# Decoder block with S5 scan, attention and convolutional gated feed-forward network

A Trainium2 kernel in Tile, and a series of changes to it. Each change is traced through the code, then its result is given.

Weights arrive as 118 units of [128, 1024] on the sync queue, three ahead, and `split_hi` and `split_lo` (`split_cols` for the first two) cut each into a high and a low F32R part on ScalarE and VectorE. `mm3` forms a product from three matmuls into each bank of a two-bank `big` tile of PSUM, and an evacuation function multiplies in the RMS scale `RS` or adds a residual. `tick` advances a segment counter, runs the events that `later` queued for that segment, and takes steps from the generator `side_work`, which interleaves the S5 scan and then attention with the projections. Activations live in the 45 slots of `heap`, and scoped pools (`xin`, `ssm`, `attn`, `mix`, `ffn`) hold the working tiles of each phase. Tile supplies the semaphores and slot waits, and `tc.manual_schedule()` is entered for the whole body.

## The inputs

The reference program's inputs, by name, type and shape:

~~~text
x_prompt: float32 [1, 512, 1024]
x_sample: float32 [8, 16, 1024]
state_ssm_re: float32 [1, 8, 32, 64]
state_ssm_im: float32 [1, 8, 32, 64]
cache_attn_k: float32 [1, 8, 512, 8, 64]
cache_attn_v: float32 [1, 8, 512, 8, 64]
cache_conv: float32 [1, 8, 2, 2816]
g_mix: float32 [1, 1024]
w_in: float32 [1, 1024, 4096]
ssm_lambda_re: float32 [1, 32, 64]
ssm_lambda_im: float32 [1, 32, 64]
ssm_log_dt: float32 [1, 32]
ssm_b_re: float32 [1, 32, 64, 16]
ssm_b_im: float32 [1, 32, 64, 16]
ssm_c_re: float32 [1, 32, 16, 64]
ssm_c_im: float32 [1, 32, 16, 64]
ssm_d: float32 [1, 32, 16]
w_ssm_glu: float32 [1, 512, 2048]
attn_rel_bias: float32 [1, 8, 257]
w_attn_up: float32 [1, 512, 1024]
w_o: float32 [1, 1024, 1024]
g_ffn: float32 [1, 1024]
w_up: float32 [1, 1024, 5632]
conv_w: float32 [1, 3, 2816]
conv_b: float32 [1, 2816]
w_down: float32 [1, 2816, 1024]
g_final: float32 [1024]
~~~

## The kernel

This version passes the check below. Parts that the changes do not touch are left out, as marked.

~~~python
import numpy as np
import concourse.bass as bass
import concourse.bacc as bacc
import concourse.tile as tile
from concourse import mybir
from concourse.bass_utils import run_bass_kernel_spmd
from contextlib import ExitStack
F32 = mybir.dt.float32
F32R = mybir.dt.float32r
I32 = mybir.dt.int32
AF = mybir.ActivationFunctionType
OP = mybir.AluOpType
PSUM = bass.MemoryType.PSUM
DRAM = bass.MemoryType.DRAM
T, NS, TS = 640, 8, 16
HT = 320
D, DFF = 1024, 2816
KD, KF = 8, 22
NC_ = 80
NEG = -1e30
EPS = 1e-6
MAGIC = 12582912.0
PARTS = (8, 8, 6)
SEG_A = 384
U_U, U_V, U_K, U_Q, U_GS, U_GA = 0, 4, 8, 12, 16, 24
U_GLU, U_UP, U_O, U_F = 32, 40, 44, 52
N_UNITS = 118
C_GM, C_GF, C_GO, C_CW, C_CB = 0, 8, 16, 24, 90
N_VEC = 112
def body(nc, tc, d, ctx):
    E = ctx.enter_context
    const = E(tc.tile_pool(name="const", bufs=1))
    wp = E(tc.tile_pool(name="wp", bufs=2))
    heap = E(tc.tile_pool(name="heap", bufs=45))
    psb = E(tc.tile_pool(name="psb", bufs=2, space=PSUM))
    pss = E(tc.tile_pool(name="pss", bufs=1, space=PSUM))
    dram = E(tc.tile_pool(name="dram", bufs=1, space=DRAM))
    E(tc.manual_schedule())
    V, A, G, PE, S = nc.vector, nc.scalar, nc.gpsimd, nc.tensor, nc.sync
    uid = [0]
    def nm(s):
        uid[0] += 1
        return f"{s}{uid[0]}"
    def ht(dt=F32, w=T):
        return heap.tile([128, w], dt, tag="T", name=nm("h"))
    def bigps():
        return psb.tile([128, 2, 512], F32, tag="big", name=nm("pb"))
    def smps(tag):
        return pss.tile([128, 512], F32, tag=tag, name=nm(tag))
    def two(t):
        return t.rearrange("p (h t) -> p h t", h=2)
    def vcol(c):
        return vec[:, c:c + 1]
    ident = const.tile([128, 128], F32, name="ident")
    ones = const.tile([128, 128], F32, name="ones")
    vec = const.tile([128, N_VEC], F32, name="vec")
    hist = const.tile([128, KF, NS, 2], F32, name="hist")
    RS = const.tile([128, T], F32, name="RS")
    rst = const.tile([128, 8], F32, name="rst")
    nc.scalar.dma_start(vec, d["vec"])
    G.memset(ones, 1.0)
    G.memset(ident, 0.0)
    G.affine_select(out=ident, in_=ident, pattern=[[-1, 128]], compare_op=OP.not_equal, fill=1.0,
                    base=0, channel_multiplier=1)
    raws, pairs = {}, {}
    def load(u):
        if u < N_UNITS:
            raws[u] = wp.tile([128, 1024], F32, tag="wr", bufs=3, name=nm("wr"))
            S.dma_start(raws[u], d["w"][u])
    res_pool = [None]
    def split_hi(u):
        if u < N_UNITS:
            if res_pool[0] is not None and u < N_UNITS - 2:
                hi = res_pool[0].tile([128, 1024], F32R, tag="rh", name=nm("rh"))
                lo = res_pool[0].tile([128, 1024], F32R, tag="rl", name=nm("rl"))
            else:
                hi = wp.tile([128, 1024], F32R, tag="wh", name=nm("wh"))
                lo = wp.tile([128, 1024], F32R, tag="wl", name=nm("wl"))
            pairs[u] = (hi, lo)
            A.activation(hi, raws[u], AF.Copy)
    def split_lo(u):
        if u < N_UNITS:
            hi, lo = pairs[u]
            V.tensor_tensor(lo, raws[u], hi.bitcast(F32), op=OP.subtract)
    def mm(ps, lhs, rhs, start, stop):
        PE.matmul(ps, lhs, rhs, start=start, stop=stop)
    def mm3(ps, u, b, x, start, stop):
        hi, lo = (z[:, b * 128:b * 128 + 128] for z in pairs[u])
        xh, xl = x
        hs = (slice(0, HT), slice(HT, T))
        for h in range(2):
            mm(ps[:, h, :HT], hi, xh[:, hs[h]], start, False)
        for h in range(2):
            mm(ps[:, h, :HT], hi, xl[:, hs[h]], False, False)
        for h in range(2):
            mm(ps[:, h, :HT], lo, xh[:, hs[h]], False, stop)
    clock = [0]
    events = {}
    def later(n, fn):
        events.setdefault(clock[0] + n, []).append(fn)
    side = [None, 0.0, 1.0]
    def tick():
        while clock[0] in events:
            for fn in events.pop(clock[0]):
                fn()
        if side[0] is not None:
            side[1] += side[2]
            while side[1] >= 1.0 and side[0] is not None:
                side[1] -= 1.0
                if next(side[0], "end") == "end":
                    side[0] = None
        clock[0] += 1
    def slot(u, segs):
        later(0, lambda: load(u + 3))
        later(0, lambda: split_hi(u + 1))
        later(2, lambda: split_lo(u + 1))
        for s in segs:
            tick()
            s()
    def split_into(dst, src, scale, d_hi, d_lo):
        hi, lo = dst
        def f_hi():
            if scale is None:
                A.activation(hi, src, AF.Copy)
            else:
                A.activation(hi, src, AF.Copy, scale=scale)
        def f_lo():
            if scale is None:
                V.tensor_tensor(lo, src, hi.bitcast(F32), op=OP.subtract)
            else:
                V.scalar_tensor_tensor(lo, src, scale, hi.bitcast(F32), op0=OP.mult, op1=OP.subtract)
        later(d_hi, f_hi)
        later(d_lo, f_lo)
    def pair(pool=None):
        if pool is None:
            return (ht(F32R), ht(F32R))
        return tuple(pool.tile([128, T], F32R, tag="ce", name=nm("ce"), bufs=4) for _ in range(2))
    def stat_steps(pool, accs, out, col, n, tags):
        p1 = smps(tags[0])
        v = pool.tile([128, 5], F32, tag="sv", name=nm("sv"), bufs=2)
        r = pool.tile([128, 5], F32, tag="sr", name=nm("sr"), bufs=2)
        y = rst[:, col:col + n]
        def s0():
            for t in range(n):
                for i, a in enumerate(accs):
                    mm(p1[:, 2 * t:2 * t + 2], a[:, t * 128:t * 128 + 128], ones[:, 0:2], i == 0,
                       i == len(accs) - 1)
            V.tensor_scalar(v[:, :n], p1[:, 0:2 * n:2], 1.0 / D, EPS, op0=OP.mult, op1=OP.add)
            A.activation(r[:, :n], v[:, :n], AF.Sqrt)
        def s1():
            V.reciprocal(y, r[:, :n])
            V.tensor_tensor(r[:, :n], y, y, op=OP.mult)
            V.tensor_tensor(r[:, :n], r[:, :n], v[:, :n], op=OP.mult)
            V.tensor_scalar(r[:, :n], r[:, :n], -0.5, 1.5, op0=OP.mult, op1=OP.add)
            V.tensor_tensor(y, y, r[:, :n], op=OP.mult)
        def s2():
            for i in range(0, n, 4):
                p2 = smps(tags[1 + i // 4])
                m = min(4, n - i)
                for t in range(m):
                    c = col + i + t
                    mm(p2[:, t * 128:t * 128 + 128], rst[:, c:c + 1].to_broadcast([128, 128]), ident,
                       True, True)
                A.activation(out[:, i * 128:(i + m) * 128], p2[:, 0:m * 128], AF.Copy)
        return s0, s1, s2
    usc = [dram.tile([128, 8 * NC_], F32, name=f"us{f}") for f in range(4)]
    ysc = [dram.tile([128, 8 * NC_], F32, name=f"ys{f}") for f in range(4)]
    Ut = []
    def shuffled(t):
        return (t.rearrange("(j h) (g c) -> j h g c", j=8, g=8).rearrange("j h g c -> (h g) j c"))
    def scan_order(t):
        p = t.rearrange("p (j c) -> p c j", j=8)
        s = t.rearrange("p (j c) -> p j c", j=8)[:, :, 0:16].rearrange("p j (i n) -> p n i j", i=2)
        return p[:, 16:80, :], s
    def cj(a):
        return a.rearrange("p (c j) -> p c j", j=8)
    def nij(a):
        return a.rearrange("p (n i j) -> p n i j", n=8, i=2)
    def u_evac(f, ps):
        ev = ht()
        pv, sv = scan_order(ev)
        V.tensor_tensor(pv[:, 0:40, :], cj(ps[:, 0, 0:320]), cj(RS[:, 0:320]), op=OP.mult)
        V.tensor_tensor(pv[:, 40:64, :], cj(ps[:, 1, 0:192]), cj(RS[:, 320:512]), op=OP.mult)
        V.tensor_tensor(sv, nij(ps[:, 1, 192:320]), nij(RS[:, 512:640]), op=OP.mult)
        G.dma_start(shuffled(usc[f]), ev.rearrange("p (j c) -> p j c", j=8))
        u = ht()
        G.dma_start(u, usc[f])
        Ut.append(u.rearrange("p (g c) -> p g c", g=8))
    def paced(ops, budget):
        acc = 0.0
        for cost, fn in ops:
            if acc and acc + cost > budget:
                yield
                acc = 0.0
            acc += cost
            fn()
        yield
    def s5():
        st = ExitStack()
        sp = st.enter_context(tc.tile_pool(name="ssm", bufs=1))
        ops = []
        def rec(cost, f, *a, **k):
            ops.append((cost, lambda: f(*a, **k)))
        def small(n=16, dt=F32):
            return sp.tile([128, n], dt, name=nm("sm"))
        lam = sp.tile([128, 3, 16], F32, name="lam")
        bm = sp.tile([128, 2, 16, 16], F32, name="bm")
        cm = sp.tile([128, 2, 16, 16], F32, name="cm")
        SV = sp.tile([128, 2, 16, 89], F32, name="SV")
# ... lines 210 to 216 left out
        def mul(o, a, b, c=C0):
            rec(c, V.tensor_tensor, o, a, b, op=OP.mult)
        def add(o, a, b, c=C0):
            rec(c, V.tensor_tensor, o, a, b, op=OP.add)
        def sub(o, a, b, c=C0):
            rec(c, V.tensor_tensor, o, a, b, op=OP.subtract)
        def ts(o, i, s1, s2, op0, op1=None):
            if op1 is None:
                rec(C0, V.tensor_scalar, o, i, s1, None, op0=op0)
            else:
                rec(C0, V.tensor_scalar, o, i, s1, s2, op0=op0, op1=op1)
        def stt(o, a, s, b, op0, op1, c=C0):
            rec(c, V.scalar_tensor_tensor, o, a, s, b, op0=op0, op1=op1)
# ... lines 230 to 284 left out
        PW = sp.tile([128, 2, 9, 16], F32, name="PW")
# ... lines 286 to 290 left out
        tq = sp.tile([128, 4, 16], F32, name="tq")
# ... lines 292 to 303 left out
        PR = sp.tile([128, 2, 16, 8], F32, name="PR")
        PF = sp.tile([128, 2, 16, 8], F32, name="PF")
        L4 = sp.tile([128, 4, 2, 2, 16], F32, name="L4")
# ... lines 307 to 326 left out
        Bc = sp.tile([128, 2, 16], F32, name="Bc")
# ... lines 328 to 339 left out
        for c in range(2):
            mul(Bc[:, c, :], Bc[:, c, :], iv)
        def cmul(o_re, o_im, a, b, t, cost, neg_im=False):
            mul(t, a[1], b[1], cost)
            mul(o_re, a[0], b[0], cost)
            sub(o_re, o_re, t, cost)
            mul(t, a[0], b[1], cost)
            mul(o_im, a[1], b[0], cost)
            if neg_im:
                f = "p a b c -> p (a b c)"
                stt(o_im.rearrange(f), o_im.rearrange(f), -1.0, t.rearrange(f), OP.mult, OP.subtract, cost)
            else:
                add(o_im, o_im, t, cost)
        bb = sp.tile([128, 2, 16, 16], F32, name="bb")
        tb = sp.tile([128, 512], F32, tag="tb", name=nm("tb"), bufs=2)
        cmul(bb[:, 0], bb[:, 1], [bm[:, c] for c in range(2)],
             [Bc[:, c, :, None].to_broadcast([128, 16, 16]) for c in range(2)],
             tb[:, 0:256].rearrange("p (a b) -> p a b", a=16), 0.33)
        Cb = [ht(F32, 512).rearrange("p (g x) -> p g x", g=16) for c in range(2)]
        for c in range(2):
            rec(0, G.memset, Cb[c], 0.0)
            for g2 in range(2):
                s = slice(g2 * 64, g2 * 64 + 64)
                rec(0, A.activation, Cb[c][s, :, g2 * 16:g2 * 16 + 16], cm[s, c], AF.Copy, scale=(1.0, -1.0)[c])
        rec(C0, V.memset, SV[:, :, :, 16:17], 0.0)
        yield from paced(ops, 0.6)
        print("prep", clock[0])
        T0p = smps("sP")
        w1s, wts = {}, {}
        def w1_ops(q):
            del ops[:]
            w1 = sp.tile([128, 2, 4, 8, 16], F32, tag="w", name=nm("w1"), bufs=3)
            tb = sp.tile([128, 512], F32, tag="tb", name=nm("tb"), bufs=2)
            g4 = slice(4 * q, 4 * q + 4)
            cmul(w1[:, 0], w1[:, 1],
                 [PR[:, c, g4, :, None].to_broadcast([128, 4, 8, 16]) for c in range(2)],
                 [bb[:, c, g4, None, :].to_broadcast([128, 4, 8, 16]) for c in range(2)],
                 tb.rearrange("p (a b c) -> p a b c", a=4, b=8), 0.6)
            w1s[q] = w1.rearrange("p c g j h -> p c g (j h)")
            return list(ops)
        def tr(q, c):
            if c == 0:
                wts[q] = sp.tile([128, 2, 4, 128], F32, tag="wt", name=nm("wt"), bufs=2)
            ps = smps("sT")
            for g in range(4):
                PE.transpose(ps[:, g * 128:(g + 1) * 128], w1s[q][:, c, g, :], ident)
            A.activation(wts[q][:, c].rearrange("p g x -> p (g x)"), ps, AF.Copy)
        def resp(q):
            for c in range(2):
                for g in range(4):
                    PE.matmul(T0p[32 * g:32 * g + 32, q * 128:q * 128 + 128], Cb[c][:, 4 * q + g, :],
                              w1s[q][:, c, g, :], start=(c == 0), stop=(c == 1), tile_position=(0, 32 * g))
        def vin(q, gg):
            ps = smps("sS")
            pv = ps[:, 0:320].rearrange("p (g c s) -> p g c s", g=2, c=2)
            for g in range(2):
                gl = 2 * gg + g
                for c in range(2):
                    for g2 in range(2):
                        mm(pv[g2 * 64:g2 * 64 + 64, g, c, :], wts[q][:, c, gl, g2 * 64:g2 * 64 + 64],
                           Ut[q][:, 2 * gl + g2, :], True, True)
            o = SV.rearrange("p c g s -> p g c s")[:, 4 * q + 2 * gg:4 * q + 2 * gg + 2]
            A.activation(o[:, :, :, 17:81], pv[:, :, :, 16:80], AF.Copy)
            A.activation(o[:, :, :, 8:16], pv[:, :, :, 0:8], AF.Copy)
            A.activation(o[:, :, :, 81:89], pv[:, :, :, 8:16], AF.Copy)
        def thunks(*fs):
            return [(0.25, f) for f in fs]
        seq = w1_ops(0)
        for q in range(4):
            w = w1_ops(q + 1) if q < 3 else []
            post = thunks(lambda q=q: tr(q, 0), lambda q=q: tr(q, 1), lambda q=q: resp(q),
                          lambda q=q: vin(q, 0), lambda q=q: vin(q, 1))
            seq += [x for pr in zip(post, w) for x in pr] + w[5:] + post[len(w):]
        yield from paced(seq, 0.9)
        print("V", clock[0])
        T0 = ht(F32, 512)
        kts, w2s = {}, {}
        T0t = ht(F32, 512)
        def t0():
            ps = smps("sT")
            for q in range(4):
                PE.transpose(ps[:, q * 128:q * 128 + 128], T0t[:, q * 128:q * 128 + 128], ident)
            V.tensor_tensor(T0, ps, dd, op=OP.add)
        def shift(q):
            ks = sp.tile([128, 8, 8, 16], F32, tag="ks", name=nm("ks"), bufs=2)
            G.memset(ks, 0.0)
            for j in range(8):
                G.dma_start(ks[0:16 * (j + 1), j].rearrange("p g h -> p (g h)"),
                            T0[16 * (7 - j):128, q * 128:q * 128 + 128])
            kts[q] = ks
        def kt(q):
            k = sp.tile([128, 8, 8, 16], F32, tag="wt", name=nm("KT"), bufs=2)
            A.activation(k.rearrange("p g j h -> p j g h"), kts[q], AF.Copy)
            kts[q] = k.rearrange("p g j h -> p g (j h)")
        def w2_ops(q):
            del ops[:]
            w2 = sp.tile([128, 2, 4, 8, 16], F32, tag="w", name=nm("w2"), bufs=3)
            tb = sp.tile([128, 512], F32, tag="tb", name=nm("tb"), bufs=2)
            g4 = slice(4 * q, 4 * q + 4)
            cmul(w2[:, 0], w2[:, 1],
                 [PF[:, c, g4, :, None].to_broadcast([128, 4, 8, 16]) for c in range(2)],
                 [cm[:, c, g4, None, :].to_broadcast([128, 4, 8, 16]) for c in range(2)],
                 tb.rearrange("p (a b c) -> p a b c", a=4, b=8), 0.6, neg_im=True)
            w2s[q] = w2.rearrange("p c g j h -> p c g (j h)")
            return list(ops)
# ... lines 445 to 450 left out
        shift(1)
        yield from paced(w2_ops(0), 0.7)
        def comb(dst, src, n, stride, lv):
            res = []
            if n > 16:
                return (comb(dst, src, 16, stride, lv)
                        + comb(dst + 16 * stride, src + 16 * stride, n - 16, stride, lv))
            o = SV[:, :, :, dst:dst + (n - 1) * stride + 1:stride]
            p = [t_[:, 0:32 * n].rearrange("p (y g n) -> p y g n", y=2, g=16) for t_ in (scr[0], scr[1])]
            for x in range(2):
                i = SV[:, x:x + 1, :, src:src + (n - 1) * stride + 1:stride].to_broadcast([128, 2, 16, n])
                l = L4[:, lv, x, :, :, None].to_broadcast([128, 2, 16, n])
                res.append((0.09 + n * 0.033, lambda x=x, i=i, l=l: V.tensor_tensor(p[x], i, l, op=OP.mult)))
            for x in range(2):
                res.append((0.19 + n * 0.033, lambda x=x: V.tensor_tensor(o, o, p[x], op=OP.add)))
            return res
        seq = []
        c0 = 17
        for lv in range(3):
            q = 1 << lv
            seq += comb(c0 + 2 * q - 1, c0 + q - 1, 32 // q, 2 * q, lv)
        for c in range(15, 64, 8):
            seq += comb(c0 + c, c0 + c - 8, 1, 1, 3)
        for lv in (2, 1, 0):
            q = 1 << lv
            seq += comb(c0 + 3 * q - 1, c0 + 2 * q - 1, 32 // q - 1, 2 * q, lv)
        seq += comb(8, 0, 8, 1, 0)
        seq += comb(81, 8, 8, 1, 0)
        w = w2_ops(1)
        print("w2", clock[0])
        yield from paced(seq, 0.6)
        print("scan", clock[0])
        yield from paced(w, 0.6)
        kt(0)
        G.dma_start(d["o_s"], SV[:, :, :, 80:89])
        yos = {}
        def yout(q, gg):
            if gg == 0:
                yos[q] = ht()
            ps = smps(("sS", "sX")[gg])
            for g in range(4):
                s = slice(gg * 64, gg * 64 + 64)
                o = ps[:, g * 80:(g + 1) * 80]
                mm(o, kts[q][:, 2 * g + gg, :], Ut[q][:, 2 * g + gg, :], True, False)
                for c in range(2):
                    mm(o, w2s[q][s, c, g, :], SV[s, c, 4 * q + g, 0:80], False, c == 1)
            A.activation(yos[q].rearrange("p (g a c) -> p g a c", g=4, a=2)[:, :, gg, :],
                         ps[:, 0:320].rearrange("p (g c) -> p g c", g=4), AF.Copy)
        for q in range(4):
            w = w2_ops(q + 2) if q < 2 else []
            post = thunks(lambda q=q: yout(q, 0), lambda q=q: yout(q, 1))
            if q < 2:
                post[1:1] = thunks(lambda q=q: shift(q + 2))
            if q < 3:
                post += thunks(lambda q=q: kt(q + 1))
            yield from paced([x for pr in zip(post, w) for x in pr] + w[len(post):] + post[len(w):], 0.7)
            G.dma_start(ysc[q], yos[q])
        st.close()
    vt_, qT, kT, yh, att = [], [], [], [], []
    def attention():
        st = ExitStack()
        ap_ = st.enter_context(tc.tile_pool(name="attn", bufs=2))
# ... lines 513 to 515 left out
        def evac(o, i):
            cnt[0] += 1
            if cnt[0] % 2:
                A.activation(o, i, AF.Copy)
            else:
                V.tensor_copy(o, i)
        QB = ap_.tile([128, 4, NS, 2, TS], F32, name="QB", bufs=1)
# ... lines 523 to 528 left out
        def exps(sb, w, mx):
            V.tensor_scalar(mx[:, 2:3], mx[:, 1:2], -1.0, None, op0=OP.mult)
            e = ap_.tile([128, T], F32, tag="e", name=nm("e"), bufs=4)
            A.activation(e[:, :w], sb[:, :w], AF.Exp, bias=mx[:, 2:3], accum_out=mx[:, 3:4])
            return e
        def tiles():
            sb = ap_.tile([128, T], F32, tag="sb", name=nm("sb"))
            mx = ap_.tile([128, 8], F32, tag="mx", name=nm("mx"), bufs=6)
            return sb, mx
        def at(t, fn):
            plan.setdefault(t, []).append(fn)
        po = [None]
        pbs, kvs, sbs = {}, {}, {}
        def load_pb(h):
            if h < 8:
                pbs[h] = ap_.tile([128, 512], F32, tag="pb", name=nm("pb"))
                S.dma_start(pbs[h], d["pbias"][h])
        def prompt(t0, h, t):
# ... lines 547 to 550 left out
            def a():
                sc = smps("sS")
                mm(sc[:, :w], qT[hp][s, 128 * t:128 * t + 128], kT[hp][s, 0:w], True, True)
                sb, mx = tiles()
                V.tensor_tensor_reduce(sb[:, :w], sc[:, :w], pbs[h][:, 512 - w:512], 1.0, -3.0e38,
                                       op0=OP.add, op1=OP.max, accum_out=mx[:, 1:2])
                m["e"], m["mx"] = exps(sb, w, mx), mx
            def n():
                e, mx = m["e"], m["mx"]
                V.reciprocal(mx[:, 4:5], mx[:, 3:4])
                V.tensor_scalar(e[:, :w], e[:, :w], mx[:, 4:5], None, op0=OP.mult)
            def b():
                e = m["e"]
                pt = smps("sT")
                for k in range(t + 1):
                    PE.transpose(pt[:, k * 128:k * 128 + 128], e[:, k * 128:k * 128 + 128], ident)
                m["eT"] = ap_.tile([128, 512], F32, tag="eT", name=nm("eT"), bufs=3)
                evac(m["eT"][:, :w], pt[:, :w])
            def c():
                if h2 == 0 and t == 0:
                    po[0] = smps("sP")
                for k in range(t + 1):
                    mm(po[0][s, 128 * t:128 * t + 128], vt_[k][:, h * 64:h * 64 + 64],
                       m["eT"][:, k * 128:k * 128 + 128], k == 0, k == t)
                if h2 == 1 and t == 3:
                    evac(att[hp][:, 0:512], po[0])
# ... lines 577 to 580 left out
        def load_kv(hp, g4):
            if g4 == 0:
                sbs[hp] = ap_.tile([128, 576], F32, tag="sbias", name=nm("sbias"), bufs=1)
                S.dma_start(sbs[hp], d["sbias"][hp])
            kc, vc = [], []
            for i in range(2):
                k = ap_.tile([128, 2, 512], F32, tag="kc", name=nm("kc"), bufs=3)
                S.dma_start(k, d["kc"][hp, g4, :, 2 * i:2 * i + 2])
                kc.append(k)
            for i in range(2):
                v = ap_.tile([128, 2, 4, 128], F32, tag="vc", name=nm("vc"), bufs=4)
# ... lines 592 to 594 left out
        def sample(t0, hp, g4):
# ... lines 596 to 612 left out
            def b():
                e, sx = m["e"], m["sx"]
                V.reciprocal(m["mx"][:, 4:5], m["mx"][:, 3:4])
                pt = smps("sT")
                for k in range(4):
                    PE.transpose(pt[:, k * 128:k * 128 + 128], e[:, k * 128:k * 128 + 128], ident)
                PE.transpose(sx[0:64, 64:192], e[:, 512:576], ident)
                m["eT"] = ap_.tile([128, 512], F32, tag="eT", name=nm("eT"), bufs=3)
                evac(m["eT"], pt)
                m["eN"] = ap_.tile([128, 128], F32, tag="eN", name=nm("eN"))
                V.tensor_copy(m["eN"][gs, :], sx[0:64, 64:192])
            def c():
# ... lines 625 to 634 left out
                m["on"] = ap_.tile([128, 128], F32, tag="on", name=nm("on"))
                V.tensor_scalar(m["on"], sx[:, 192:320], m["mx"][:, 4:5], None, op0=OP.mult)
            def e_():
                sx = m["sx"]
                PE.transpose(sx[:, 320:448], m["on"], ident)
                for h2 in range(2):
                    s = slice(64 * h2, 64 * h2 + 64)
                    evac(att[hp][s, cols].rearrange("p (n i) -> p n i", n=4),
                         sx[s, 320:448].rearrange("p (n a i) -> p n a i", n=4, a=2)[:, :, h2, :])
# ... lines 644 to 661 left out
        def load_y():
            if len(ys) < 4:
                y = ap_.tile([128, T], F32, tag="sb", name=nm("y"))
                S.dma_start(y.rearrange("p (j c) -> p j c", j=8), shuffled(ysc[len(ys)]))
                ys.append(y)
        for t in range(t0 + 15):
            for fn in plan.get(t, []):
                fn()
            if t == t0 + 2:
                load_y()
                load_y()
            yield
        for f in range(4):
            pv, sv = scan_order(ys[f])
            g = ap_.tile([128, T], F32, tag="e", name=nm("g"), bufs=4)
            A.activation(g[:, 0:512].rearrange("p (c j) -> p c j", j=8), pv, AF.Gelu_apprx_tanh)
            A.activation(g[:, 512:640].rearrange("p (n i j) -> p n i j", n=8, i=2), sv, AF.Gelu_apprx_tanh)
            p = pair()
            A.activation(p[0], g, AF.Copy)
            V.tensor_tensor(p[1], g, p[0].bitcast(F32), op=OP.subtract)
            yh.append(p)
            load_y()
            yield
        st.close()
    def side_work():
        yield from s5()
        print("s5 done at segment", clock[0])
        side[2] = 172 / (249 - clock[0])
        yield from attention()
    xh = []
    xctx = ExitStack()
    xin = xctx.enter_context(tc.tile_pool(name="xin", bufs=1))
    accs = [xin.tile([128, T], F32, name=f"acc{i}") for i in range(2)]
    A.activation(rst, ones[:, 0:8], AF.Sqrt)
    xs = [xin.tile([128, T], F32, name=f"x{k}") for k in range(KD)]
    for u in range(2):
        raws[u] = wp.tile([128, 1024], F32, tag="wr", bufs=3, name=nm("wr"))
    c0, c1 = slice(0, 256), slice(256, 1024)
    S.dma_start(raws[0][:, c0], d["w"][0, :, c0])
    S.dma_start(xs[0], d["x"][0])
    S.dma_start(raws[1][:, c0], d["w"][1, :, c0])
    S.dma_start(xs[1], d["x"][1])
    S.dma_start(raws[0][:, c1], d["w"][0, :, c1])
    S.dma_start(xs[2], d["x"][2])
    S.dma_start(raws[1][:, c1], d["w"][1, :, c1])
    for k in range(3, KD):
        S.dma_start(xs[k], d["x"][k])
    load(2)
    for u in range(2):
        pairs[u] = (wp.tile([128, 1024], F32R, tag="wh", name=nm("wh")),
                    wp.tile([128, 1024], F32R, tag="wl", name=nm("wl")))
    def split_cols(u, c):
        A.activation(pairs[u][0][:, c], raws[u][:, c], AF.Copy)
        V.tensor_tensor(pairs[u][1][:, c], raws[u][:, c], pairs[u][0][:, c].bitcast(F32), op=OP.subtract)
    def split_x(k):
        g = vcol(C_GM + k)
        h, l = pair()
        A.activation(h, xs[k], AF.Copy, scale=g)
        V.scalar_tensor_tensor(l, xs[k], g, h.bitcast(F32), op0=OP.mult, op1=OP.subtract)
        xh.append((h, l))
    def square(k):
        q = xin.tile([128, T], F32, tag="q" + "ap"[k % 2], name=nm("q"), bufs=2)
        A.activation(q if k > 1 else accs[k], xs[k], AF.Square)
        if k > 1:
            V.tensor_tensor(accs[k % 2], accs[k % 2], q, op=OP.add)
    def square_h(pool, acc, src, first):
        if first:
            A.activation(acc, src, AF.Square)
        else:
            q = pool.tile([128, T], F32, tag="q", name=nm("q"), bufs=2)
            A.activation(q, src, AF.Square)
            V.tensor_tensor(acc, acc, q, op=OP.add)
    split_cols(0, c0)
    split_x(0)
    split_cols(1, c0)
    ps01 = [bigps(), bigps()]
    for k in range(KD):
        if k:
            split_x(k)
        if k == 1:
            split_cols(0, c1)
            split_cols(1, c1)
        if k > 1:
            square(k - 2)
        if k < 5:
            for u in range(2):
                mm3(ps01[u], u, k, xh[k], k == 0, False)
    for k in (6, 7):
        square(k)
    for k in range(5, KD):
        mm3(ps01[0], 0, k, xh[k], False, k == KD - 1)
    load(3)
    load(4)
    st = stat_steps(xin, accs, RS, 0, 5, ("sS", "sT", "sX"))
    st[0]()
    split_hi(2)
    for k in (5, 6):
        mm3(ps01[1], 1, k, xh[k], False, False)
    st[1]()
    split_lo(2)
    st[2]()
    mm3(ps01[1], 1, 7, xh[7], False, True)
    xctx.close()
    later(0, lambda: u_evac(0, ps01[0]))
    later(0, lambda: u_evac(1, ps01[1]))
    def proj(u, acts, evac):
        ps = bigps()
        slot(u, [lambda k=k: mm3(ps, u, k, acts[k], k == 0, k == KD - 1) for k in range(KD)])
        later(0, lambda: evac(ps))
    proj(2, xh, lambda ps: u_evac(2, ps))
    side[0] = side_work()
    proj(3, xh, lambda ps: u_evac(3, ps))
    def v_units():
        vt_.extend(ht(F32, 512) for _ in range(5))
        b0, b1 = bigps(), bigps()
        banks = [b0[:, 0], b0[:, 1], b1[:, 0], b1[:, 1], smps("sX")]
        def seg(j, t, i):
            hi, lo = (z[:, i * 512:(i + 1) * 512] for z in pairs[U_V + j])
            k = 2 * j + i
            s = slice(t * 128, t * 128 + 128)
            mm(banks[t], xh[k][0][:, s], hi, k == 0, False)
            mm(banks[t], xh[k][0][:, s], lo, False, False)
            mm(banks[t], xh[k][1][:, s], hi, False, k == KD - 1)
            if k == KD - 1 and t in (1, 3, 4):
                def ev():
                    for t_ in ((0, 1), (2, 3), (4,))[t // 2]:
                        A.activation(vt_[t_], banks[t_], AF.Copy, scale=rst[:, t_:t_ + 1])
                        G.dma_start(d["o_v"][t_], vt_[t_])
                later(0, ev)
        for j in range(4):
            slot(U_V + j, [lambda t=t, i=i: seg(j, t, i) for t in range(5) for i in range(2)])
    def qk_evac(f, ps, dst, scale):
        o = ht()
        if scale is None:
            V.tensor_tensor(two(o), ps[:, :, :HT], two(RS), op=OP.mult)
            G.dma_start(d["o_k"][f], o)
        else:
            V.scalar_tensor_tensor(two(o), ps[:, :, :HT], scale, two(RS), op0=OP.mult, op1=OP.mult)
        dst.append(o)
# ... lines 801 to 806 left out
    def gate_evac(ps):
        o = ht()
        V.tensor_tensor(two(o), ps[:, :, :HT], two(RS), op=OP.mult)
        gates.append(o)
# ... lines 811 to 820 left out
    mp = mctx.enter_context(tc.tile_pool(name="mix", bufs=2))
    def sigmoid(t):
        A.activation(t, t, AF.Sigmoid)
    def glu(i):
        pa, pb = bigps(), bigps()
        def ev_b():
            s = mp.tile([128, T], F32, tag="sB", name=nm("sB"))
            A.activation(two(s), pb[:, :, :HT], AF.Sigmoid)
            later(2, lambda: V.tensor_tensor(gates[i], gates[i], s, op=OP.mult))
        def seg(k):
            if k < 4:
                mm3(pa, U_GLU + i, k, yh[k], k == 0, k == 3)
            else:
                mm3(pb, U_GLU + i, k, yh[k - 4], k == 4, k == 7)
# ... lines 835 to 849 left out
    def up(u):
        pp = [bigps(), bigps()]
        def ev(j):
            i = 2 * u + j
            m = gates[8 + i]
            V.tensor_tensor(two(m), pp[j][:, :, :HT], two(m), op=OP.mult)
            V.tensor_tensor(m, m, gates[i], op=OP.add)
            p = pair()
            split_into(p, m, None, 1, 2)
            mixh.append(p)
        later(4, lambda: ev(0))
        slot(U_UP + u, [lambda k=k: mm3(pp[k // 4], U_UP + u, k, ah[k % 4], k % 4 == 0, k % 4 == 3)
                        for k in range(8)])
        later(0, lambda: ev(1))
# ... lines 864 to 866 left out
    acc2 = mp.tile([128, T], F32, name="acc2", bufs=1)
    xr = {}
    def load_x(i):
        if i < 8:
            xr[i] = mp.tile([128, T], F32, tag="xr", name=nm("xr"))
            S.dma_start(xr[i], d["x"][i])
    def o_evac(i, ps):
        h = ht()
        V.tensor_tensor(two(h), ps[:, :, :HT], two(xr[i]), op=OP.add)
        load_x(i + 2)
        p = pair()
        split_into(p, h, vcol(C_GF + i), 0, 1)
        hn.append(p)
        h_.append(h)
        later(2, lambda: square_h(mp, acc2, h, i == 0))
        if i == 7:
            st = stat_steps(mp, [acc2], RS, 0, 5, ("sS", "sT", "sX"))
            for j, f in enumerate(st):
                later(4 + j, f)
    load_x(0)
    load_x(1)
    later(7, lambda: None)
    def o_proj(i):
        ps = bigps()
        slot(U_O + i, [lambda k=k: mm3(ps, U_O + i, k, mixh[k], k == 0, k == 7) for k in range(8)])
        later(0, lambda: o_evac(i, ps))
    for i in range(8):
# ... lines 894 to 897 left out
    NA = 2 + 512 + NS * 18
    L = NA - 2
    def c_sample(c):
        return bass.AP(tensor=c.tensor, offset=c.offset + 514, ap=[c.ap[0], [18, NS], [1, TS]])
    state = {}
    def a_evac(f, ps):
        a = fp[0].tile([128, NA], F32, tag="a", name=nm("a"))
        asm = a[:, 514:NA].rearrange("p (n s) -> p n s", n=NS)
        G.memset(a[:, 0:2], 0.0)
        G.tensor_copy(asm[:, :, 0:2], hist[:, f])
        V.tensor_tensor(a[:, 2:322], ps[:, 0, :HT], RS[:, 0:320], op=OP.mult)
        V.tensor_tensor(a[:, 322:514], ps[:, 1, 0:192], RS[:, 320:512], op=OP.mult)
        V.tensor_tensor(asm[:, :, 2:18], ps[:, 1, 192:320].rearrange("p (n i) -> p n i", n=NS),
                        RS[:, 512:640].rearrange("p (n i) -> p n i", n=NS), op=OP.mult)
        c = fp[0].tile([128, L], F32, tag="c", name=nm("c"))
        def conv(j):
            if j == 0:
                G.tensor_copy(oc[0][:, f, 0:2], a[:, 512:514])
                G.tensor_copy(oc[0][:, f, 2:18].rearrange("p (n s) -> p n s", n=NS), asm[:, :, 16:18])
                V.tensor_scalar(c, a[:, 0:L], vcol(C_CW + 3 * f), vcol(C_CB + f), op0=OP.mult, op1=OP.add)
            else:
                V.scalar_tensor_tensor(c, a[:, j:L + j], vcol(C_CW + 3 * f + j), c, op0=OP.mult, op1=OP.add)
        def gelu():
            g = fp[0].tile([128, T], F32, tag="g", name=nm("g"))
            A.activation(g[:, 0:512], c[:, 0:512], AF.Gelu_apprx_tanh)
            A.activation(g[:, 512:640].rearrange("p (n i) -> p n i", n=NS), c_sample(c), AF.Gelu_apprx_tanh)
            state[f] = g
# ... lines 925 to 927 left out
    def b_evac(f, ps, dst):
        g = state[f]
        b = fp[0].tile([128, T], F32, tag="b", name=nm("b"))
        V.tensor_tensor(two(b), ps[:, :, :HT], two(RS), op=OP.mult)
        def prod():
            V.tensor_tensor(g, g, b, op=OP.mult)
        later(1, prod)
        split_into(dst, g, None, 2, 3)
    u = U_F
    f0 = 0
    for part, nf in enumerate(PARTS):
        cs = []
        for j in range(nf):
            f = f0 + j
            if fp[0] is None:
                def open_fp():
                    mctx.close()
                    fp[0] = fctx.enter_context(tc.tile_pool(name="ffn", bufs=2))
                    oc[0] = fp[0].tile([128, KF, 18], F32, name="oc", bufs=1)
# ... lines 947 to 950 left out
            if part == 2 and j == nf - 1:
                res_pool[0] = fctx.enter_context(tc.tile_pool(name="res", bufs=4))
# ... lines 953 to 955 left out
        if part < 2:
            def down(i, u, cs):
                ps = bigps()
                slot(u, [lambda k=k: mm3(ps, u, k, cs[k], k == 0, k == 7) for k in range(8)])
                later(0, lambda: V.tensor_tensor(two(h_[i]), ps[:, :, :HT], two(h_[i]), op=OP.add))
            for i in range(8):
                down(i, u + i, cs)
            u += 8
    segs = ((0, SEG_A), (SEG_A, T))
    accs = [ht(), ht()]
    rs3 = [None]
    def fin_evac(sg, i, ps):
        a, b = segs[sg]
        hs = h_[i][:, a:b]
        V.tensor_tensor(hs, ps, hs, op=OP.add)
        def sq():
            if i == 0:
                A.activation(accs[sg][:, 0:b - a], hs, AF.Square)
            else:
                q = fin_tmp()
                A.activation(q[:, 0:b - a], hs, AF.Square)
                V.tensor_tensor(accs[sg][:, 0:b - a], accs[sg][:, 0:b - a], q[:, 0:b - a], op=OP.add)
        (later if sg == 0 else now)(1, sq)
    def now(n, fn):
        fn()
    qs = []
    def fin_tmp():
        qs.append(ht())
        return qs[-1]
    def fin_out(sg, i):
        a, b = segs[sg]
        o = ht()
        V.scalar_tensor_tensor(o[:, 0:b - a], h_[i][:, a:b], vcol(C_GO + i), RS[:, a:b], op0=OP.mult, op1=OP.mult)
        (S if i % 2 == 0 or sg == 0 else nc.scalar).dma_start(d["o_y"][i, :, a:b], o[:, 0:b - a])
    nk = PARTS[2]
    cur = [None]
    def fin_mm(sg, b):
        i, k = divmod(b, nk)
        if k == 0:
            cur[0] = bigps()
        a, e = segs[sg]
        ps = cur[0][:, 0, 0:e - a]
        hi, lo = (z[:, (b % 8) * 128:(b % 8) * 128 + 128] for z in pairs[u + b // 8])
        ch, cl = cs[k]
        mm(ps, hi, ch[:, a:e], k == 0, False)
        mm(ps, hi, cl[:, a:e], False, False)
        mm(ps, lo, ch[:, a:e], False, k == nk - 1)
        if k == nk - 1:
            later(0, lambda: fin_evac(sg, i, ps))
            if i == 7:
                st = stat_steps(const, [accs[sg]], RS[:, a:e], (0, 3)[sg], (e - a) // 128, ("sS", "sT", "sX"))
                if sg == 0:
                    for j, f in enumerate(st):
                        later(4 + 2 * j, f)
                    for j in range(8):
                        later(11 + 4 * j, lambda j=j: fin_out(0, j))
                else:
                    fin.extend(st)
    fin = []
    for j in range(6):
# ... lines 1016 to 1025 left out
    while events:
        tick()
    fctx.close()
def _blocks(w):
    k, f = w.shape
    return w.reshape(k // 128, 128, f // 128, 128).transpose(2, 0, 1, 3)
def _units(blocks):
    n = blocks.shape[0] // 8
    return blocks.reshape(n, 8, 128, 128).transpose(0, 2, 1, 3).reshape(n, 128, 1024)
def layout(i):
# ... lines 1036 to 1066 left out
    def gp(a):
        return a.reshape(16, 2, 64).transpose(1, 2, 0).reshape(128, 16)
    ldt = np.broadcast_to(i["ssm_log_dt"][0][:, None], (32, 64))
    o["lam"] = c(np.stack([gp(i["ssm_lambda_re"][0]), gp(i["ssm_lambda_im"][0]), gp(ldt)], 1))
    def gph(a):
        return a.reshape(16, 2, 64, 16).transpose(1, 2, 0, 3).reshape(128, 16, 16)
# ... lines 1073 to 1077 left out
    o["dd"] = dd.reshape(128, 512)
    def st(a):
        return a.reshape(8, 16, 2, 64).transpose(2, 3, 1, 0).reshape(128, 16, 8)
    o["s0"] = c(np.stack([st(i["state_ssm_re"][0]), st(i["state_ssm_im"][0])], 1))
# ... lines 1082 to 1098 left out
OUTS = {"o_y": (8, 128, T), "o_k": (4, 128, T), "o_v": (5, 128, 512), "o_s": (128, 2, 16, 9), "o_c": (128, KF, 18)}
def build(arrays):
    nc = bacc.Bacc("TRN2", target_bir_lowering=False, num_devices=1)
    d = {}
    for name, a in arrays.items():
        d[name] = nc.dram_tensor("in_" + name, a.shape, mybir.dt.from_np(a.dtype), kind="ExternalInput").ap()
    for name, s in OUTS.items():
        d[name] = nc.dram_tensor(name, s, F32, kind="ExternalOutput").ap()
    with tile.TileContext(nc) as tc, ExitStack() as ctx:
        body(nc, tc, d, ctx)
    return nc
# ... lines 1110 to 1115 left out
    def c(a, *shape):
        return np.ascontiguousarray(a.reshape(shape))
# ... lines 1118 to 1124 left out
def kernel(**inputs):
    a = layout({k: np.asarray(v) for k, v in inputs.items()})
    nc = build(a)
    r = run_bass_kernel_spmd(nc, [{"in_" + k: v for k, v in a.items()}], core_ids=[0])
    return unpack(r.results[0])
~~~

## The check

Each version is built for the chip and then run in the instruction-level simulator with its race detector on. The run must end, and the outputs must be finite and agree with the reference within bounds. A version can fail by a data race (a PSUM bank conflict among them), a semaphore race, a deadlock, NaN or inf, wrong values, a read of memory that it has not written, or a refusal by the build. The simulator fills memory that was never written with NaN and refuses most reads of bytes that still belong to an earlier tile. Tile gives a tile its slot at its first write; tiles of one tag take their slots in the order in which the code first writes them, while other ready work may be reordered; a deadlock over slots is found when the kernel is built.

## Change 1, to the kernel above

This one passes the check and is taken as given; a later change starts from it.

~~~diff
--- before.py
+++ after.py
@@ -57,8 +57,13 @@
     hist = const.tile([128, KF, NS, 2], F32, name="hist")
     RS = const.tile([128, T], F32, name="RS")
     rst = const.tile([128, 8], F32, name="rst")
+    eps = const.tile([128, 1], F32, name="eps")
     nc.scalar.dma_start(vec, d["vec"])
     G.memset(ones, 1.0)
+    warm = smps("sX")
+    for _ in range(9):
+        PE.matmul(warm[:, 0:128], ones, ones, start=True, stop=True)
+    G.memset(eps, EPS)
     G.memset(ident, 0.0)
     G.affine_select(out=ident, in_=ident, pattern=[[-1, 128]], compare_op=OP.not_equal, fill=1.0,
                     base=0, channel_multiplier=1)
@@ -138,6 +143,7 @@
     def stat_steps(pool, accs, out, col, n, tags):
         p1 = smps(tags[0])
         v = pool.tile([128, 5], F32, tag="sv", name=nm("sv"), bufs=2)
+        psums = []
         r = pool.tile([128, 5], F32, tag="sr", name=nm("sr"), bufs=2)
         y = rst[:, col:col + n]
         def s0():
@@ -363,7 +369,6 @@
                 rec(0, A.activation, Cb[c][s, :, g2 * 16:g2 * 16 + 16], cm[s, c], AF.Copy, scale=(1.0, -1.0)[c])
         rec(C0, V.memset, SV[:, :, :, 16:17], 0.0)
         yield from paced(ops, 0.6)
-        print("prep", clock[0])
         T0p = smps("sP")
         w1s, wts = {}, {}
         def w1_ops(q):
@@ -410,8 +415,7 @@
             post = thunks(lambda q=q: tr(q, 0), lambda q=q: tr(q, 1), lambda q=q: resp(q),
                           lambda q=q: vin(q, 0), lambda q=q: vin(q, 1))
             seq += [x for pr in zip(post, w) for x in pr] + w[5:] + post[len(w):]
-        yield from paced(seq, 0.9)
-        print("V", clock[0])
+        yield from paced(seq, 0.7)
         T0 = ht(F32, 512)
         kts, w2s = {}, {}
         T0t = ht(F32, 512)
@@ -477,9 +481,7 @@
         seq += comb(8, 0, 8, 1, 0)
         seq += comb(81, 8, 8, 1, 0)
         w = w2_ops(1)
-        print("w2", clock[0])
         yield from paced(seq, 0.6)
-        print("scan", clock[0])
         yield from paced(w, 0.6)
         kt(0)
         G.dma_start(d["o_s"], SV[:, :, :, 80:89])
@@ -686,7 +688,7 @@
     def side_work():
         yield from s5()
         print("s5 done at segment", clock[0])
-        side[2] = 172 / (249 - clock[0])
+        side[2] = 1.35
         yield from attention()
     xh = []
     xctx = ExitStack()
@@ -721,9 +723,14 @@
         xh.append((h, l))
     def square(k):
         q = xin.tile([128, T], F32, tag="q" + "ap"[k % 2], name=nm("q"), bufs=2)
-        A.activation(q if k > 1 else accs[k], xs[k], AF.Square)
-        if k > 1:
-            V.tensor_tensor(accs[k % 2], accs[k % 2], q, op=OP.add)
+        if k % 2:
+            G.tensor_tensor(q if k > 1 else accs[1], xs[k], xs[k], op=OP.mult)
+            if k > 1:
+                G.tensor_tensor(accs[1], accs[1], q, op=OP.add)
+        else:
+            A.activation(q if k else accs[0], xs[k], AF.Square)
+            if k:
+                V.tensor_tensor(accs[0], accs[0], q, op=OP.add)
     def square_h(pool, acc, src, first):
         if first:
             A.activation(acc, src, AF.Square)
~~~

## Change 2, on top of change 1

~~~diff
--- before.py
+++ after.py
@@ -57,13 +57,8 @@
     hist = const.tile([128, KF, NS, 2], F32, name="hist")
     RS = const.tile([128, T], F32, name="RS")
     rst = const.tile([128, 8], F32, name="rst")
-    eps = const.tile([128, 1], F32, name="eps")
     nc.scalar.dma_start(vec, d["vec"])
     G.memset(ones, 1.0)
-    warm = smps("sX")
-    for _ in range(9):
-        PE.matmul(warm[:, 0:128], ones, ones, start=True, stop=True)
-    G.memset(eps, EPS)
     G.memset(ident, 0.0)
     G.affine_select(out=ident, in_=ident, pattern=[[-1, 128]], compare_op=OP.not_equal, fill=1.0,
                     base=0, channel_multiplier=1)
@@ -143,7 +138,6 @@
     def stat_steps(pool, accs, out, col, n, tags):
         p1 = smps(tags[0])
         v = pool.tile([128, 5], F32, tag="sv", name=nm("sv"), bufs=2)
-        psums = []
         r = pool.tile([128, 5], F32, tag="sr", name=nm("sr"), bufs=2)
         y = rst[:, col:col + n]
         def s0():
@@ -369,6 +363,7 @@
                 rec(0, A.activation, Cb[c][s, :, g2 * 16:g2 * 16 + 16], cm[s, c], AF.Copy, scale=(1.0, -1.0)[c])
         rec(C0, V.memset, SV[:, :, :, 16:17], 0.0)
         yield from paced(ops, 0.6)
+        print("prep", clock[0])
         T0p = smps("sP")
         w1s, wts = {}, {}
         def w1_ops(q):
@@ -416,6 +411,7 @@
                           lambda q=q: vin(q, 0), lambda q=q: vin(q, 1))
             seq += [x for pr in zip(post, w) for x in pr] + w[5:] + post[len(w):]
         yield from paced(seq, 0.7)
+        print("V", clock[0])
         T0 = ht(F32, 512)
         kts, w2s = {}, {}
         T0t = ht(F32, 512)
@@ -481,7 +477,9 @@
         seq += comb(8, 0, 8, 1, 0)
         seq += comb(81, 8, 8, 1, 0)
         w = w2_ops(1)
+        print("w2", clock[0])
         yield from paced(seq, 0.6)
+        print("scan", clock[0])
         yield from paced(w, 0.6)
         kt(0)
         G.dma_start(d["o_s"], SV[:, :, :, 80:89])
~~~

The warm-up matmuls, the `eps` tile and the `psums` list are removed, and four progress prints return to `s5`. Two things are to be checked: whether no remaining instruction reads `eps`, `warm` or `psums`, and whether the `sX` tag and the opening matmuls into `ps01` depend on nothing that the removed matmuls supplied.

In the version it starts from, `eps` is written by `G.memset(eps, EPS)` and named nowhere else, `warm` is only a matmul output, and `psums` is an empty list that no line uses. `s0` takes `EPS` as an immediate of `V.tensor_scalar`. The four prints read `clock[0]` and emit no instruction. No remaining instruction loses an operand.

The first writer of tag `sX` is now `s2` of the opening `stat_steps`. With `n` = 5 it puts four columns into `sT` and the fifth into `sX`, where one matmul with start set writes `p2[:, 0:128]` and the copy reads `p2[:, 0:m * 128]` with `m` = 1, the same 128 columns. The Trainium skill's page "PSUM — Partial Sum Buffer" says that such a first matmul clears the written-bits and overwrites, so earlier bank contents do not matter.

Each half of a `ps01` tile is a bank of 512 fp32, and its first matmul at `k == 0` has start set. `ones` and `ident` keep their own GPSIMD writers, which Tile orders before the readers. The removed matmuls supplied no data.

Verdict: it passes the check.

Result: the version passed the check.

## Change 3, to the kernel above

~~~diff
--- before.py
+++ after.py
@@ -362,8 +362,7 @@
                 s = slice(g2 * 64, g2 * 64 + 64)
                 rec(0, A.activation, Cb[c][s, :, g2 * 16:g2 * 16 + 16], cm[s, c], AF.Copy, scale=(1.0, -1.0)[c])
         rec(C0, V.memset, SV[:, :, :, 16:17], 0.0)
-        yield from paced(ops, 0.6)
-        print("prep", clock[0])
+        yield from paced(ops, 0.5)
         T0p = smps("sP")
         w1s, wts = {}, {}
         def w1_ops(q):
@@ -404,14 +403,17 @@
             A.activation(o[:, :, :, 81:89], pv[:, :, :, 8:16], AF.Copy)
         def thunks(*fs):
             return [(0.25, f) for f in fs]
-        seq = w1_ops(0)
+        al = w1_ops(0) + w1_ops(1) + w1_ops(2) + w1_ops(3)
+        seq, al = al[:9], al[9:]
         for q in range(4):
-            w = w1_ops(q + 1) if q < 3 else []
             post = thunks(lambda q=q: tr(q, 0), lambda q=q: tr(q, 1), lambda q=q: resp(q),
                           lambda q=q: vin(q, 0), lambda q=q: vin(q, 1))
-            seq += [x for pr in zip(post, w) for x in pr] + w[5:] + post[len(w):]
+            for p in post:
+                seq += [p] + al[:1]
+                al = al[1:]
+            seq += al[:1]
+            al = al[1:]
         yield from paced(seq, 0.9)
-        print("V", clock[0])
         T0 = ht(F32, 512)
         kts, w2s = {}, {}
         T0t = ht(F32, 512)
~~~

All four `w1_ops` lists are now built up front and dealt out one operation per `post` step after the first nine, and the preparation is paced at 0.5. Two things are to be checked: whether all operations of `w1_ops(q)` are issued before `tr(q, 0)` reads `w1s[q]`, and whether tag `w`, with three slots, can free the tile of `w1s[0]` for the first write of `w1s[3]`.

`w1_ops(q)` clears `ops`, records the six operations of `cmul` and returns a copy, so `al` holds 24 operations, and those of `q` have indices 6q to 6q + 5. `seq` opens with indices 0 to 8, then `q` = 0 and 1 deal six more each, one after each `post` step and one at the end, and `q` = 2 deals the last three. Indices 0 to 8 precede `tr(0, 0)`, 0 to 14 precede `tr(1, 0)`, 0 to 20 precede `tr(2, 0)`, and all 24 precede `tr(3, 0)`. The last indices needed are 5, 11, 17 and 23, so every `w1s[q]` is complete in time.

For tag `w`, a tile takes its slot at its first write, not at the early call. `w1s[3]` is first written by index 19, dealt after `vin(1, 1)`. The last reader of `w1s[0]` is `resp(0)`, dealt before index 11. Its slot is released by work that needs no later operation. Each `tb` is finished by index 6q + 5, before the next is started, so its two slots suffice.

At a budget of 0.9 both orders take 26 steps. The slower preparation is absorbed by `side[2] = 172 / (249 - clock[0])`.

Verdict: it passes the check.

Result: the version passed the check.

## Change 4, on top of change 2

~~~diff
--- before.py
+++ after.py
@@ -135,7 +135,7 @@
         if pool is None:
             return (ht(F32R), ht(F32R))
         return tuple(pool.tile([128, T], F32R, tag="ce", name=nm("ce"), bufs=4) for _ in range(2))
-    def stat_steps(pool, accs, out, col, n, tags):
+    def stat_steps(pool, acc, out, col, n, tags):
         p1 = smps(tags[0])
         v = pool.tile([128, 5], F32, tag="sv", name=nm("sv"), bufs=2)
         r = pool.tile([128, 5], F32, tag="sr", name=nm("sr"), bufs=2)
@@ -363,7 +363,6 @@
                 rec(0, A.activation, Cb[c][s, :, g2 * 16:g2 * 16 + 16], cm[s, c], AF.Copy, scale=(1.0, -1.0)[c])
         rec(C0, V.memset, SV[:, :, :, 16:17], 0.0)
         yield from paced(ops, 0.6)
-        print("prep", clock[0])
         T0p = smps("sP")
         w1s, wts = {}, {}
         def w1_ops(q):
@@ -411,7 +410,6 @@
                           lambda q=q: vin(q, 0), lambda q=q: vin(q, 1))
             seq += [x for pr in zip(post, w) for x in pr] + w[5:] + post[len(w):]
         yield from paced(seq, 0.7)
-        print("V", clock[0])
         T0 = ht(F32, 512)
         kts, w2s = {}, {}
         T0t = ht(F32, 512)
@@ -477,9 +475,7 @@
         seq += comb(8, 0, 8, 1, 0)
         seq += comb(81, 8, 8, 1, 0)
         w = w2_ops(1)
-        print("w2", clock[0])
         yield from paced(seq, 0.6)
-        print("scan", clock[0])
         yield from paced(w, 0.6)
         kt(0)
         G.dma_start(d["o_s"], SV[:, :, :, 80:89])
~~~

The second parameter of `stat_steps` is renamed from `accs` to `acc` with its body unchanged, and four prints are removed. Two things are to be checked: whether the name `accs` inside `s0` resolves at each call to the tiles that the caller passes, and whether every tile that `s0` reads is written and still allocated when it runs.

`s0` still loops over `enumerate(accs)`, but the parameter is now `acc`, so Python takes `accs` from `body`. There it is first the pair of `xin` tiles and, before the final phase, `[ht(), ht()]`. The opening call therefore reads the right tiles. The call `stat_steps(mp, [acc2], ...)` reads the `xin` pair instead, long after `xctx.close()`.

`xin` has slots for 14 tiles of 2,560 bytes per partition, 35,840 in all, beside four small statistics slots. `heap` takes 115,200, `wp` 28,672 and `const` over 5,000 of about 208 KiB, leaving some 63,600. The printed `ssm` tiles exceed 55,000, so `ssm` takes over the space of `xin` and waits for its tiles to be released.

The release of `accs` now waits for the `s0` matmuls after `o_proj(7)`. These write `p1` of tag `sS`, which has one slot and whose tiles are first written in the order of the code, so they come after the `sS` tiles of `vin` and `yout`. Both need `ssm` tiles written, and those writes wait for the release. The circle closes when the kernel is built. The final call would sum both `accs` for either segment, but the schedule does not get that far.

Verdict: it deadlocks.

Result: the version deadlocked.

~~~text
DeadlockException: Deadlock detected!
  line 1128, in kernel: nc = build(a)
  line 1108, in build: with tile.TileContext(nc) as tc, ExitStack() as ctx:
~~~

## Change 5, to the kernel above

~~~diff
--- before.py
+++ after.py
@@ -135,16 +135,14 @@
         if pool is None:
             return (ht(F32R), ht(F32R))
         return tuple(pool.tile([128, T], F32R, tag="ce", name=nm("ce"), bufs=4) for _ in range(2))
-    def stat_steps(pool, accs, out, col, n, tags):
+    def stat_steps(pool, acc, out, col, n, tags):
         p1 = smps(tags[0])
         v = pool.tile([128, 5], F32, tag="sv", name=nm("sv"), bufs=2)
         r = pool.tile([128, 5], F32, tag="sr", name=nm("sr"), bufs=2)
         y = rst[:, col:col + n]
         def s0():
             for t in range(n):
-                for i, a in enumerate(accs):
-                    mm(p1[:, 2 * t:2 * t + 2], a[:, t * 128:t * 128 + 128], ones[:, 0:2], i == 0,
-                       i == len(accs) - 1)
+                mm(p1[:, 2 * t:2 * t + 2], acc[:, t * 128:t * 128 + 128], ones[:, 0:2], True, True)
             V.tensor_scalar(v[:, :n], p1[:, 0:2 * n:2], 1.0 / D, EPS, op0=OP.mult, op1=OP.add)
             A.activation(r[:, :n], v[:, :n], AF.Sqrt)
         def s1():
@@ -363,7 +361,6 @@
                 rec(0, A.activation, Cb[c][s, :, g2 * 16:g2 * 16 + 16], cm[s, c], AF.Copy, scale=(1.0, -1.0)[c])
         rec(C0, V.memset, SV[:, :, :, 16:17], 0.0)
         yield from paced(ops, 0.6)
-        print("prep", clock[0])
         T0p = smps("sP")
         w1s, wts = {}, {}
         def w1_ops(q):
@@ -410,8 +407,7 @@
             post = thunks(lambda q=q: tr(q, 0), lambda q=q: tr(q, 1), lambda q=q: resp(q),
                           lambda q=q: vin(q, 0), lambda q=q: vin(q, 1))
             seq += [x for pr in zip(post, w) for x in pr] + w[5:] + post[len(w):]
-        yield from paced(seq, 0.9)
-        print("V", clock[0])
+        yield from paced(seq, 0.7)
         T0 = ht(F32, 512)
         kts, w2s = {}, {}
         T0t = ht(F32, 512)
@@ -477,9 +473,7 @@
         seq += comb(8, 0, 8, 1, 0)
         seq += comb(81, 8, 8, 1, 0)
         w = w2_ops(1)
-        print("w2", clock[0])
         yield from paced(seq, 0.6)
-        print("scan", clock[0])
         yield from paced(w, 0.6)
         kt(0)
         G.dma_start(d["o_s"], SV[:, :, :, 80:89])
@@ -686,13 +680,12 @@
     def side_work():
         yield from s5()
         print("s5 done at segment", clock[0])
-        side[2] = 172 / (249 - clock[0])
+        side[2] = 1.35
         yield from attention()
     xh = []
     xctx = ExitStack()
     xin = xctx.enter_context(tc.tile_pool(name="xin", bufs=1))
-    accs = [xin.tile([128, T], F32, name=f"acc{i}") for i in range(2)]
-    A.activation(rst, ones[:, 0:8], AF.Sqrt)
+    acc = xin.tile([128, T], F32, name="acc")
     xs = [xin.tile([128, T], F32, name=f"x{k}") for k in range(KD)]
     for u in range(2):
         raws[u] = wp.tile([128, 1024], F32, tag="wr", bufs=3, name=nm("wr"))
@@ -719,12 +712,7 @@
         A.activation(h, xs[k], AF.Copy, scale=g)
         V.scalar_tensor_tensor(l, xs[k], g, h.bitcast(F32), op0=OP.mult, op1=OP.subtract)
         xh.append((h, l))
-    def square(k):
-        q = xin.tile([128, T], F32, tag="q" + "ap"[k % 2], name=nm("q"), bufs=2)
-        A.activation(q if k > 1 else accs[k], xs[k], AF.Square)
-        if k > 1:
-            V.tensor_tensor(accs[k % 2], accs[k % 2], q, op=OP.add)
-    def square_h(pool, acc, src, first):
+    def square(pool, acc, src, first):
         if first:
             A.activation(acc, src, AF.Square)
         else:
@@ -742,28 +730,26 @@
             split_cols(0, c1)
             split_cols(1, c1)
         if k > 1:
-            square(k - 2)
+            square(xin, acc, xs[k - 2], k == 2)
         if k < 5:
             for u in range(2):
                 mm3(ps01[u], u, k, xh[k], k == 0, False)
-    for k in (6, 7):
-        square(k)
-    for k in range(5, KD):
-        mm3(ps01[0], 0, k, xh[k], False, k == KD - 1)
+    for u in range(2):
+        for k in range(5, KD):
+            mm3(ps01[u], u, k, xh[k], False, k == KD - 1)
     load(3)
     load(4)
-    st = stat_steps(xin, accs, RS, 0, 5, ("sS", "sT", "sX"))
+    for k in (KD - 2, KD - 1):
+        square(xin, acc, xs[k], False)
+    split_hi(2)
+    split_lo(2)
+    st = stat_steps(xin, acc, RS, 0, 5, ("sS", "sT", "sX"))
     st[0]()
-    split_hi(2)
-    for k in (5, 6):
-        mm3(ps01[1], 1, k, xh[k], False, False)
-    st[1]()
-    split_lo(2)
-    st[2]()
-    mm3(ps01[1], 1, 7, xh[7], False, True)
-    xctx.close()
-    later(0, lambda: u_evac(0, ps01[0]))
-    later(0, lambda: u_evac(1, ps01[1]))
+    later(0, st[1])
+    later(1, st[2])
+    later(2, xctx.close)
+    later(2, lambda: u_evac(0, ps01[0]))
+    later(2, lambda: u_evac(1, ps01[1]))
     def proj(u, acts, evac):
         ps = bigps()
         slot(u, [lambda k=k: mm3(ps, u, k, acts[k], k == 0, k == KD - 1) for k in range(KD)])
@@ -878,9 +864,9 @@
         split_into(p, h, vcol(C_GF + i), 0, 1)
         hn.append(p)
         h_.append(h)
-        later(2, lambda: square_h(mp, acc2, h, i == 0))
+        later(2, lambda: square(mp, acc2, h, i == 0))
         if i == 7:
-            st = stat_steps(mp, [acc2], RS, 0, 5, ("sS", "sT", "sX"))
+            st = stat_steps(mp, acc2, RS, 0, 5, ("sS", "sT", "sX"))
             for j, f in enumerate(st):
                 later(4 + j, f)
     load_x(0)
@@ -1003,7 +989,7 @@
         if k == nk - 1:
             later(0, lambda: fin_evac(sg, i, ps))
             if i == 7:
-                st = stat_steps(const, [accs[sg]], RS[:, a:e], (0, 3)[sg], (e - a) // 128, ("sS", "sT", "sX"))
+                st = stat_steps(const, accs[sg], RS[:, a:e], (0, 3)[sg], (e - a) // 128, ("sS", "sT", "sX"))
                 if sg == 0:
                     for j, f in enumerate(st):
                         later(4 + 2 * j, f)
~~~

Sums of squares go into a single `acc`, `square_h` becomes `square`, side-work pacing changes, and `st[1]`, `st[2]` and `xctx.close` of the opening move into ticks of `proj(2)`, with the two `u_evac` calls put off to its third. Two things are to be checked: whether `proj(2)` can obtain a `big` slot while both `ps01` tiles await `RS`, and whether `acc` holds all eight squares when `s0` reads it.

Tag `big` has `bufs=2`, and after the opening both slots hold `ps01[0]` and `ps01[1]`, whose readers are the two `u_evac` calls. `later(0, st[1])`, `later(1, st[2])` and `later(2, ...)` queue the statistics and these readers as events. `proj(2)` then takes a third `big` tile. Its first tick runs `st[1]` and issues `mm3` for `k` = 0 into that tile; only the second tick runs `st[2]`, and only the third runs `u_evac`.

That first matmul waits for a `big` slot. The slot needs `u_evac`, which reads `RS`. `RS` needs the `p2` matmuls of `st[2]`, which stand behind the waiting matmul on PE, since `tc.manual_schedule()` is entered for the whole body. The circle is closed. Tag `wr` jams with it: `split_lo(3)` sits behind `u_evac` on VectorE, so `raws[3]`, `raws[4]` and `raws[5]` keep all three slots and `load(6)` waits.

`acc` itself is complete: the loop squares `xs[0]` to `xs[5]`, and `xs[6]` and `xs[7]` follow before `st[0]()`. The kernel cannot be built.

Verdict: it deadlocks.

Result: the version deadlocked.

~~~text
DeadlockException: Deadlock detected!
Tile pb40_304 (needed by I-315, InstMatmult from kernel.py::86) is waiting for a slot of tag 'big' of pool 'psb' (bufs=2); all of that tag's slots are held by pb10_134, pb11_135.
Tile wr53_396 (needed by I-397, InstDMACopy from kernel.py::69) is waiting for a slot of tag 'wr' of pool 'wp' (bufs=3); all of that tag's slots are held by wr31_280, wr32_282, wr41_310.
If the tiles on a line above must be live at the same time, raise bufs= for their tag or give some of them another tag.
  line 1113, in kernel: nc = build(a)
  line 1093, in build: with tile.TileContext(nc) as tc, ExitStack() as ctx:
~~~

## Change 6, on top of change 2

~~~diff
--- before.py
+++ after.py
@@ -685,8 +685,7 @@
         st.close()
     def side_work():
         yield from s5()
-        print("s5 done at segment", clock[0])
-        side[2] = 1.35
+        side[2] = 172 / (249 - clock[0])
         yield from attention()
     xh = []
     xctx = ExitStack()
@@ -696,14 +695,19 @@
     xs = [xin.tile([128, T], F32, name=f"x{k}") for k in range(KD)]
     for u in range(2):
         raws[u] = wp.tile([128, 1024], F32, tag="wr", bufs=3, name=nm("wr"))
-    c0, c1 = slice(0, 256), slice(256, 1024)
-    S.dma_start(raws[0][:, c0], d["w"][0, :, c0])
-    S.dma_start(xs[0], d["x"][0])
-    S.dma_start(raws[1][:, c0], d["w"][1, :, c0])
+    c0, c1, c2 = slice(0, 128), slice(128, 512), slice(512, 1024)
+    def load_cols(u, c):
+        S.dma_start(raws[u][:, c], d["w"][u, :, c])
+    load_cols(0, c0)
+    S.dma_start(xs[0][:, :HT], d["x"][0, :, :HT])
+    S.dma_start(xs[0][:, HT:], d["x"][0, :, HT:])
+    load_cols(1, c0)
+    load_cols(0, c1)
     S.dma_start(xs[1], d["x"][1])
-    S.dma_start(raws[0][:, c1], d["w"][0, :, c1])
+    load_cols(1, c1)
     S.dma_start(xs[2], d["x"][2])
-    S.dma_start(raws[1][:, c1], d["w"][1, :, c1])
+    load_cols(0, c2)
+    load_cols(1, c2)
     for k in range(3, KD):
         S.dma_start(xs[k], d["x"][k])
     load(2)
~~~

The first two weight loads are cut into three column ranges `c0`, `c1`, `c2`, `xs[0]` is loaded in halves, and `side[2]` is again computed from `clock[0]`. Two things are to be checked: whether `attention` at that rate fills `yh` and `att` before they are read, and whether `split_cols` writes every column of `pairs[0]` and `pairs[1]` that `mm3` reads.

`side[0] = side_work()` is set only after `proj(2)`, and `side[2]` is computed when `s5` has ended, as 172 steps over the segments left to 249. A later end of `s5` gives a faster rate. None of this is reached before the opening loop has sent its matmuls to PE, so in the order of the code the second place comes first.

There `load_cols` brings all of `raws[0]` and `raws[1]`: columns 0 to 127, 128 to 511 and 512 to 1023. The splits are still `split_cols(0, c0)`, `split_cols(1, c0)` and, at `k == 1`, both units with `c1`. With the new slices they write columns 0 to 127 and 128 to 511 of `pairs[0]` and `pairs[1]`. No line calls `split_cols` with `c2`.

`mm3` reads columns `b * 128` to `b * 128 + 127`. For `k` = 0 to 3 these end at 511. At `k` = 4 and `u` = 0 the first matmul takes `hi` from columns 512 to 639 of the `wh` tile of `pairs[0]`, which nothing has written. The `lo` tile, `pairs[1]` and blocks 5 to 7 have the same gap but are read later. On a chip stale bytes would enter the sums.

Verdict: it reads memory that it has not written, or goes out of bounds.

Result: the version read memory that it had not written, or went out of bounds.

~~~text
RuntimeError: Attempt to read data for sbuf tensor wh4_127 (id: 25) accessed memory that's uninitialized
~~~
